# A change to a kernel

A Trainium2 kernel in raw Bass. Each change is traced through the code before it is run; then its result is given, and at the end why.

## The inputs

From the reference program:

~~~python
D_MODEL = 1024
BATCH = 1
SEQ = 512
DEPTH = 1
DEC_BATCH = 8
DEC_SEQ = 8
PAST_LEN = 2048
PAGE_SIZE = 128
HEAD_DIM = 64
N_HEADS_A = 8
N_HEADS_B = 8
D_A = N_HEADS_A * HEAD_DIM
D_B = N_HEADS_B * HEAD_DIM
DECAY_LORA = 64
AAA_LORA = 64
GATE_LORA = 128
D_FF = 2816
Q_BLOCK = 128
NORM_EPS = 1e-6
LNX_EPS = 64e-5
N_SHIFT = 3 * D_A + DECAY_LORA + AAA_LORA + GATE_LORA
N_IN = N_SHIFT + 3 * D_B + N_HEADS_B + 2 * D_MODEL
kernel_name = "rwkv7_fox_gated_hybrid_step"
_drawn_inputs = setup_inputs
def setup_inputs(seed: int = 0) -> dict:
    key = jax.random.key(seed)
    ks = iter(jax.random.split(key, 64))
    f32 = jnp.float32
    nrm = lambda shape, scale: scale * jax.random.normal(next(ks), shape, f32)
    L = DEPTH
    n_pages = PAST_LEN // PAGE_SIZE
    n_pool = (DEC_BATCH * n_pages * 5) // 4
    d_in = D_MODEL ** -0.5
    inp = {}
    inp["x_prompt"] = nrm((BATCH, SEQ, D_MODEL), 1.0)
    inp["x_sample"] = nrm((DEC_BATCH, DEC_SEQ, D_MODEL), 1.0)
    inp["cache_k"] = nrm((L, n_pool, PAGE_SIZE, N_HEADS_B, HEAD_DIM), 1.0)
    inp["cache_v"] = nrm((L, n_pool, PAGE_SIZE, N_HEADS_B, HEAD_DIM), 1.0)
    inp["cache_logf"] = jax.nn.log_sigmoid(3.0 + nrm((L, n_pool, PAGE_SIZE, N_HEADS_B), 0.5))
    inp["state_wkv"] = nrm((L, DEC_BATCH, N_HEADS_A, HEAD_DIM, HEAD_DIM), 0.1)
    inp["state_shift"] = nrm((L, DEC_BATCH, N_SHIFT), 1.0)
    perm = jax.random.permutation(next(ks), n_pool)
    inp["page_table"] = perm[:DEC_BATCH * n_pages].reshape(DEC_BATCH, n_pages).astype(jnp.int32)
    gain = lambda n: 1.0 + nrm((L, n), 0.05)
    inp["ffn1_norm"] = gain(D_MODEL)
    inp["ffn1_wg"] = nrm((L, D_MODEL, D_FF), d_in)
    inp["ffn1_wu"] = nrm((L, D_MODEL, D_FF), d_in)
    inp["ffn1_wd"] = nrm((L, D_FF, D_MODEL), D_FF ** -0.5)
    inp["mix_norm"] = gain(D_MODEL)
    inp["w_in"] = nrm((L, D_MODEL, N_IN), d_in)
    inp["shift_mu"] = jax.random.uniform(next(ks), (L, N_SHIFT), f32)
    inp["rwkv_w0"] = -2.0 + nrm((L, D_A), 1.0)
    inp["rwkv_w2"] = nrm((L, DECAY_LORA, D_A), 0.5 * DECAY_LORA ** -0.5)
    inp["rwkv_a0"] = nrm((L, D_A), 0.1)
    inp["rwkv_a2"] = nrm((L, AAA_LORA, D_A), 0.5 * AAA_LORA ** -0.5)
    inp["rwkv_g2"] = nrm((L, GATE_LORA, D_A), GATE_LORA ** -0.5)
    inp["rwkv_k_k"] = 0.85 + nrm((L, D_A), 0.05)
    inp["rwkv_k_a"] = 1.0 + nrm((L, D_A), 0.05)
    inp["rwkv_r_k"] = nrm((L, N_HEADS_A, HEAD_DIM), 0.1)
    inp["rwkv_lnx_w"] = gain(D_A)
    inp["rwkv_lnx_b"] = nrm((L, D_A), 0.02)
    inp["fox_b_f"] = 3.0 + nrm((L, N_HEADS_B), 0.5)
    inp["fox_q_norm"] = gain(HEAD_DIM)
    inp["fox_k_norm"] = gain(HEAD_DIM)
    inp["w_o_a"] = nrm((L, D_A, D_MODEL), D_A ** -0.5)
    inp["w_o_b"] = nrm((L, D_B, D_MODEL), D_B ** -0.5)
    inp["w_out"] = nrm((L, D_MODEL, D_MODEL), d_in)
    inp["ffn2_norm"] = gain(D_MODEL)
    inp["ffn2_wg"] = nrm((L, D_MODEL, D_FF), d_in)
    inp["ffn2_wu"] = nrm((L, D_MODEL, D_FF), d_in)
    inp["ffn2_wd"] = nrm((L, D_FF, D_MODEL), D_FF ** -0.5)
    return inp
def setup_inputs(seed=0):
    import zlib
    import numpy as np
    out = dict(_drawn_inputs(seed))
    spreads = {}
    factors = {'cache_logf': 7.542,
     'rwkv_lnx_w': 4.458,
     'rwkv_lnx_b': 8.0,
     'fox_q_norm': 8.0,
     'ffn2_norm': 3.044}
    for name, (base, spread) in spreads.items():
        noise = np.random.default_rng([zlib.crc32(name.encode()), seed]).standard_normal(out[name].shape)
        drawn = base * np.exp(spread * noise) if base else spread * noise
        out[name] = __import__('jax').numpy.asarray(drawn.astype(out[name].dtype))
    for name, factor in factors.items():
        out[name] = (out[name] * factor).astype(out[name].dtype)
    return out
~~~

## The kernel

This version passes the check below. Parts that the changes do not touch are left out, as marked.

~~~python
from contextlib import ExitStack
import numpy as np
import concourse.bass as bass
from concourse import mybir
F32 = mybir.dt.float32
F32R = mybir.dt.float32r
I32 = mybir.dt.int32
ACT = mybir.ActivationFunctionType
ALU = mybir.AluOpType
AX = mybir.AxisListType
P = 128
D = 1024
DK = D // P
SEQ = 512
NB, NT = 8, 8
TOK = SEQ + NB * NT
HALF = TOK // 2
DH = 64
NH = 8
FT = NH * DH // P
D_FF = 2816
UP = (12, 10)
N_SH = 14
N_P = 27
N_GATE = 16
# ... lines 26 to 44 left out
CCOL, N_CCOL = columns(CC_COLS)
CCOL2, N_CCOL2 = columns(CC2_COLS)
PCOL, N_PCOL = columns(PC_COLS)
class Tile:
    def __init__(self, first, i, j):
        self.n = 4 * i + j
        self.t = first + self.n
        self.slot = (first + j) % 4
        self.pair = (first + j) % 2
        self.use = i + (first + j) // 4
        self.couple = 2 * i + j // 2
        self.twin = j // 2 % 2
        self.odd = j % 2
        self.turn = i
def tiles(eng, first, count):
    turns = count // 4
    if turns > 1:
        with eng.Fori(0, turns) as i:
            for j in range(4):
                yield Tile(first, i, j)
    elif turns:
        for j in range(4):
            yield Tile(first, 0, j)
    for j in range(count % 4):
        yield Tile(first, turns, j)
class Chain:
    def __init__(self, eng, sem):
        self.eng, self.sem, self.n, self.turn, self.inside = eng, sem, 0, None, 0
# ... lines 73 to 77 left out
        self.before, self.per, self.n, self.turn = self.n, per, 0, i * per + self.n
    def end(self, turns):
        assert self.n == self.per, (self.sem, self.n, self.per)
        self.n, self.turn = self.before + turns * self.per, None
class Semaphores:
    def __init__(self, nc):
        self.nc, self.held = nc, []
    def __call__(self, name):
        self.held.append(self.nc.alloc_semaphore(name=name))
# ... lines 87 to 89 left out
    def __exit__(self, kind, error, trace):
        if kind is None:
            self.nc.clear_and_free_semaphores(self.held)
            self.nc.all_engine_barrier()
class Dense:
    def __init__(self, sems, nc):
        self.nc = nc
        sem = sems
        self.landed = [sem(f"w_landed{s}") for s in range(4)]
        self.rounded = sem("w_rounded")
        self.split_done = sem("w_split")
        self.mm_done = sem("w_multiplied")
        self.evacuated = sem("w_evacuated")
        self.t = 0
    def buffers(self, ctx, tag, k=SLOTK, raw=None):
        nc = self.nc
        sb = lambda n, s, d: ctx.enter_context(nc.sbuf_tensor(n, s, d))
        self.raw = sb("w_raw" + tag, [P, 4, k, P], F32) if raw is None else raw
        self.wh = sb("w_hi" + tag, [P, 2, k, P], F32R)
        self.wl = sb("w_lo" + tag, [P, 2, k, P], F32R)
        self.ps = ctx.enter_context(nc.psum_tensor("ps" + tag, [P, 4, 2, 512], F32))
    def stage(self, count):
        first, self.t = self.t, self.t + count
        return first, count
    def seed(self, sp):
        sp.nop().then_inc(self.split_done, 4)
        sp.nop().then_inc(self.mm_done, 4)
        sp.nop().then_inc(self.evacuated, 4)
    def load(self, sp, st, kn, src):
        for x in tiles(sp, *st):
            sp.wait_ge(self.split_done, x.t + 1)
# ... lines 121 to 159 stand in the diff
        self.y = sb("n_y", [P, 2, TOK])
        self.squared, self.added, self.summed, self.meaned = sem("n_squared"), sem("n_added"), sem("n_summed"), sem("n_meaned")
        self.rooted, self.inverted, self.spread = sem("n_rooted"), sem("n_inverted"), sem("n_spread")
        self.scaled, self.high, self.split = sem("n_scaled"), sem("n_high"), sem("n_split")
    def act(self, act):
        nc = self.nc
# ... lines 166 to 183 stand in the diff
        for j, (at, lo, hi) in enumerate(self.BLOCKS):
# ... lines 185 to 194 stand in the diff
            if k:
                dve.wait_ge(self.added, k)
                nc.vector.tensor_tensor(self.sum[:], self.sum[:], self.sq[:, k % 2], ALU.add).then_inc(self.added, 1)
            else:
# ... lines 199 to 220 stand in the diff
        dense.buffers(ctx, tag)
# ... lines 222 to 242 stand in the diff
                down = w_down[half]
                dense.load(sp, stages[2 * half + 1], n, lambda t: down[bass.ds(t, 1)].rearrange("a p k n -> p (a k) n"))
            if store is not None:
                sp.wait_ge(y_added, 2 + 2 * DK)
# ... lines 247 to 260 stand in the diff
                    act.wait_ge(dense.mm_done, t.t + 5)
                    if not t.odd:
                        act.wait_ge(hid_split, before[half] + t.couple + 1)
                    buf, func = ((gate, ACT.Silu), (up, ACT.Copy))[t.odd]
                    nc.scalar.activation(halves(buf[:, t.twin]), dense.out(t), func).then_inc(dense.evacuated, 1)
                for t in tiles(act, *stages[2 * half + 1]):
                    act.wait_ge(dense.mm_done, t.t + 5)
                    act.wait_ge(y_added, DK * half + t.n + 1)
                    nc.scalar.activation(halves(y[:, t.odd]), dense.out(t), ACT.Copy, scale=0.5)\
                        .then_inc(dense.evacuated, 1)
        @block.gpsimd
# ... lines 272 to 278 stand in the diff
                for t in tiles(pool, *stages[2 * half]):
                    if not t.odd:
                        continue
                    pool.wait_ge(dense.evacuated, t.t + 5)
                    c = before[half] + t.couple
                    k, b = bass.ds(t.couple, 1), slice(t.twin, t.twin + 1)
                    nc.gpsimd.tensor_tensor(up[:, b], gate[:, b], up[:, b], ALU.mult).then_inc(hid_link, 1)
                    pool.wait_ge(hid_link, 2 * c + 1)
                    nc.gpsimd.tensor_copy(hh[:, k], up[:, b]).then_inc(hid_link, 1)
                    pool.wait_ge(hid_link, 2 * c + 2)
                    nc.gpsimd.tensor_tensor(hl[:, k], up[:, b], hh[:, k].bitcast(F32), ALU.subtract)\
                        .then_inc(hid_split, 1)
                for t in tiles(pool, *stages[2 * half + 1]):
                    pool.wait_ge(dense.evacuated, t.t + 5)
                    xn = x[:, bass.ds(t.n, 1)]
# ... lines 294 to 306 stand in the diff
        sem = sems
# ... lines 308 to 314 stand in the diff
        plain, gates = dense.stage(N_P), dense.stage(N_GATE)
        block = ctx.enter_context(nc.Block())
        @block.sync
        def _(sp):
            sp.dma_start(x_dram, x[:]).then_inc(x_saved, 16)
            dense.load(sp, plain, DK, lambda n: w_in[bass.ds(n, 1)].rearrange("a p k n -> p (a k) n"))
            dense.load(sp, gates, DK, lambda n: w_in[N_P:][bass.ds(n, 1)].rearrange("a p k n -> p (a k) n"))
            sp.wait_ge(x_saved, 16)
        @block.gpsimd
        def _(pool):
            for s in gate_stored:
                pool.nop().then_inc(s, 16)
            pool.dma_start(table[:], table_dram).then_inc(table_in, 16)
            nc.gpsimd.memset(past[0:64, 0:1], 0.0)
            pool.wait_ge(table_in, 16)
            for b in range(NB):
                with pool.Fori(0, PAGES) as j:
                    page = pool.value_load(table[0:1, bass.ds(PAGES * b + PAGES - 1 - j, 1)], min_val=0, max_val=NPOOL - 1)
                    pool.dma_start(past[NH * b:NH * b + NH, bass.ds(1 + j * PAGE, PAGE)],
                                   logf_dram[bass.ds(page, 1)].rearrange("a h n -> (a h) n")).then_inc(past_in, 16)
# ... lines 335 to 342 stand in the diff
            norm.act(act)
            for t in tiles(act, *plain):
                act.wait_ge(dense.mm_done, t.t + 5)
                out = pb[:, bass.ds(t.n, 1)].rearrange("p a (h n) -> p (a h) n", h=2)
                nc.scalar.activation(out, dense.out(t), ACT.Copy).then_inc(dense.evacuated, 1)
            for t in tiles(act, *gates):
                act.wait_ge(dense.mm_done, t.t + 5)
                act.wait_ge(gate_stored[t.odd], 16 * t.couple + 16)
                nc.scalar.activation(halves(gate[:, t.odd]), dense.out(t), ACT.Sigmoid).then_inc(dense.evacuated, 1)
                act.wait_ge(dense.evacuated, t.t + 5)
                act.dma_start(gates_dram[bass.ds(t.n, 1)].rearrange("a p n -> p (a n)"), gate[:, t.odd])\
                   .then_inc(gate_stored[t.odd], 16)
            for s in gate_stored:
                act.wait_ge(s, 16 * (N_GATE // 2) + 16)
# ... lines 357 to 364 stand in the diff
def prepare(sems, nc, pb, C, keep, past, dram):
    with ExitStack() as ctx:
        sb = lambda n, s, d=F32: ctx.enter_context(nc.sbuf_tensor(n, s, d))
        sem = sems
        ps = ctx.enter_context(nc.psum_tensor("c_ps", [P, 4, 2, 512], F32))
        c2 = sb("c_c2", [P, N_CCOL2])
        K = lambda name, rows=P: c2[0:rows, CCOL2[name]:CCOL2[name] + CC2_COLS[name]]
        lora = sb("c_lora", [P, 512])
# ... lines 373 to 377 left out
        st = sb("c_st", [24, TOK])
# ... lines 379 to 384 left out
        loaded, mixed, shifted, lora_act = sem("c_loaded"), sem("c_mixed"), sem("c_shifted"), sem("c_lora_act")
# ... lines 386 to 391 left out
        block = ctx.enter_context(nc.Block())
        @block.sync
        def _(sp):
            sp.dma_start(lora[:], dram["lora"]).then_inc(loaded, 16)
            sp.dma_start(shift[:], dram["shift_in"]).then_inc(loaded, 16)
            sp.dma_start(c2[:], dram["c2"]).then_inc(loaded, 16)
# ... lines 398 to 408 left out
        def _(dve):
# ... lines 410 to 415 left out
            for a, n in ((LW0, 2), (K0, 4), (R0, 4), (V0, 4)):
# ... lines 417 to 423 left out
                for i in range(n):
                    last = nc.vector.scalar_tensor_tensor(p[:, i], d[:, i], par("mu", a + i), p[:, i], ALU.mult, ALU.add)
                link(last)
                dve.nop().then_inc(mixed, 1)
            for ft in range(FT):
                last = nc.vector.tensor_scalar(kk[:, ft], pb[:, K0 + ft], par("kk", ft), -1.0, ALU.mult, ALU.mult)
# ... lines 430 to 458 left out
            for i in range(12):
                dve.wait_ge(spread, i + 1)
                src = ps[:, i % 4, :, 0:HALF]
# ... lines 462 to 487 left out
        def _(act):
# ... lines 489 to 498 left out
            for i in range(12):
                if i >= 2:
                    act.wait_ge(sq_used, i - 1)
                src = pb[:, FQ0 + i] if i < 8 else kk[:, i - 8]
# ... lines 503 to 515 left out
        def _(pe):
# ... lines 517 to 554 left out
class Rwkv:
    TR, BANKS = 3, 2
    def __init__(self, ctx, sems, nc, tag, T, levels, pb, C, keep, buf, sample):
        self.nc, self.T, self.levels, self.pb, self.C, self.keep, self.sample = nc, T, levels, pb, C, keep, sample
        self.bank, self.cc, self.e1, self.e3, self.ar = buf["bank"], buf["cc"], buf["e1"], buf["e3"], buf["ar"]
        self.bf, self.kf, self.vf, self.bt, self.kt, self.vt = (buf[n] for n in ("bf", "kf", "vf", "bt", "kt", "vt"))
        self.ntg, self.nkg, self.x, self.xt, self.tt = (buf[n] for n in ("ntg", "nkg", "x", "xt", "tt"))
        self.rs, self.us = buf["rs"], buf["us"]
# ... lines 563 to 568 left out
        sem = lambda n: sems(n + tag)
        self.gram_heads = 512 // (2 * T)
        self.rounds = 3 + 2 * (NH // self.gram_heads)
        self.centred, self.exped, self.shifted, self.ready = sem("rw_centred"), sem("rw_exped"), sem("rw_shifted"), sem("rw_ready")
        self.v_copied, self.mm, self.ev = sem("rw_v_copied"), sem("rw_mm"), sem("rw_evacuated")
# ... lines 574 to 582 left out
    def heads(self, g):
        first = g % (NH // self.gram_heads)
# ... lines 585 to 593 left out
    def dve_operands(self, dve, c):
# ... lines 595 to 608 left out
        else:
            first = keep["mexp"][:, 2, :, bass.ds(c, 1)]
# ... lines 611 to 616 left out
    def pe_gram(self, pe, c, n):
# ... lines 618 to 625 left out
        bank = self.bank[n % 2]
        if n < self.TR:
            src = (self.bf, self.kf, self.vf)[n]
            for f in range(FT):
                mm = nc.tensor.transpose(bank[0:T, f * P:f * P + P], src[:, f, 0:T], self.C["ident"])
        else:
            g = n - self.TR
            src = self.bf if g < NH // gh else self.kf
# ... lines 634 to 645 left out
        bank = self.bank[n % 2]
# ... lines 647 to 687 left out
    def dve_t(self, dve, c, level, bt):
        T = self.T
        mask = self.C["lev"][0:T, level * P:level * P + T][:, None, :].broadcast_to([T, 4, T])
        src = self.bank[bt].rearrange("p (h m) -> p h m", h=4)[0:T, :, 0:T]
        dve.wait_ge(self.t_mm[bt], c * self.levels + level + 1)
        self.nc.vector.tensor_tensor(self.view(self.tt, bt), src, mask, ALU.mult).then_inc(self.t_ev[bt], 1)
    def dve_xt(self, dve, c, level, bt):
        T, L = self.T, self.levels
        src = self.bank[bt].rearrange("p (h m) -> p h m", h=4)[0:T, :, 0:T]
# ... lines 697 to 704 left out
        src = self.bank[bt].rearrange("p (h m) -> p h m", h=4)[0:self.T, :, 0:self.T]
# ... lines 706 to 762 left out
        src = self.bank[0][:, 0:FT * DH].rearrange("p (f v) -> p f v", f=FT)
# ... lines 764 to 843 left out
        src = self.bank[f % 2].rearrange("p (b v) -> p b v", b=NB)
# ... lines 845 to 850 left out
    def __init__(self, ctx, sems, nc, pb, C, keep, banks):
        self.nc, self.pb, self.C, self.keep = nc, pb, C, keep
        sb = lambda n, s, d=F32: ctx.enter_context(nc.sbuf_tensor(n, s, d))
        sem = sems
        self.b_s, self.b_t, self.b_o = banks
        self.q, self.k, self.v = sb("fp_q", [P, SEQ], F32), sb("fp_k", [P, SEQ]), sb("fp_v", [P, SEQ])
        self.sel, self.bias, self.vt = sb("fp_sel", [NH, 2, P]), sb("fp_bias", [P, 2, SEQ]), sb("fp_vt", [P, 4, P])
        self.s, self.p, self.pt = sb("fp_s", [P, 2, SEQ]), sb("fp_p", [P, 2, SEQ]), sb("fp_pt", [P, 2, 4, P])
        self.nm, self.rsum = sb("fp_nm", [P, 8]), sb("fp_rsum", [P, 8])
        self.copied, self.masked, self.bias_mm, self.bias_ev = sem("fp_copied"), sem("fp_masked"), sem("fp_bias_mm"), sem("fp_bias_ev")
        self.causal, self.vt_mm, self.vt_ev = sem("fp_causal"), sem("fp_vt_mm"), sem("fp_vt_ev")
        self.s_mm, self.s_ev, self.maxed, self.exped = sem("fp_s_mm"), sem("fp_s_ev"), sem("fp_maxed"), sem("fp_exped")
        self.inverted, self.p_done, self.t_mm, self.t_ev, self.o_mm, self.o_ev = (
            sem("fp_inverted"), sem("fp_p_done"), sem("fp_t_mm"), sem("fp_t_ev"), sem("fp_o_mm"), sem("fp_o_ev"))
# ... lines 865 to 965 left out
        self.nc, self.pb, self.C, self.keep, self.dram = nc, pb, C, keep, dram
        sb = lambda n, s, d=F32: ctx.enter_context(nc.sbuf_tensor(n, s, d))
        sem = sems
# ... lines 969 to 991 left out
    def load(self, sp, c):
        sp.wait_ge(self.t_mm, 5 * c + 1)
        later = self.dram["later"][bass.ds(2 * NH * c, 2 * NH)]
        sp.dma_start(self.s[:, 0:PAST], later[:, None, :].broadcast_to([2 * NH, NT, PAST])).then_inc(self.bias_in, 16)
        for buf, used, landed, src in ((self.kr, self.k_used, self.k_in, "keys"), (self.vr, self.v_used, self.v_in, "values")):
            with sp.Fori(0, 2 * PAGES // self.RING) as i:
                for n in range(self.RING):
                    j, k = n // 2, n % 2
                    at = 2 * PAGES * c + PAGES * k + PAGES - 1 - j - self.RING // 2 * i
                    page = sp.value_load(self.table[0:1, bass.ds(at, 1)], min_val=0, max_val=NPOOL - 1)
                    sp.wait_ge(used, 2 * PAGES * c + self.RING * i + n + 1)
                    sp.dma_start(buf[:, n], self.dram[src][bass.ds(page, 1)].rearrange("a p n -> p (a n)"))\
                      .then_inc(landed[n], 16)
# ... lines 1005 to 1036 left out
        bank = self.ring[(5 + q) % 2]
# ... lines 1038 to 1065 left out
        bank = self.ring[g % 2]
# ... lines 1067 to 1083 left out
        nc, bank, pages = self.nc, self.ring[(5 + q) % 2], self.pages(q)
# ... lines 1085 to 1141 left out
def mix(nc, pb, C, keep, past, spare, dram):
    with Semaphores(nc) as sems, ExitStack() as ctx:
        sb = lambda n, s, d=F32: ctx.enter_context(nc.sbuf_tensor(n, s, d))
        sem = sems
        bank = [ctx.enter_context(nc.psum_tensor(f"m_bank{i}", [P, 512], F32)) for i in range(8)]
# ... lines 1147 to 1149 left out
        buf = dict(bank=[bank[0][:], bank[1][:]], e1=early[0][:, 0], e3=early[0][:, 1], bf=early[1][:, 0], kf=early[1][:, 1],
                   cc=early[2][:, 0], vf=early[2][:, 1], tt=late[0], xt=late[1], x=late[2],
# ... lines 1152 to 1158 left out
        block = ctx.enter_context(nc.Block())
        @block.sync
        def _(sp):
            fs.load_table(sp)
            with sp.Fori(0, NCH) as c:
                fs.load(sp, c)
            sp.wait_ge(chunk.done, 1 + NCH)
            sp.dma_start(dram["state_prompt"], buf["s"][:]).then_inc(out, 16)
            sp.wait_ge(out, 16)
        @block.gpsimd
        def _(pool):
            fs.seed(pool)
            with pool.Fori(0, NCH) as c:
                for step, n in TURN:
                    if step == "operands":
                        chunk.pool_v(pool, c)
                    if step == "fp_copy":
                        fp.pool(pool, c)
        @block.vector
        def _(dve):
# ... lines 1179 to 1215 left out
        def _(act):
# ... lines 1217 to 1240 left out
        def _(pe):
# ... lines 1242 to 1278 left out
    with Semaphores(nc) as sems, ExitStack() as ctx:
        sb = lambda n, s, d=F32: ctx.enter_context(nc.sbuf_tensor(n, s, d))
        sem = sems
        bank = [ctx.enter_context(nc.psum_tensor(f"s_bank{i}", [P, 512], F32)) for i in range(2)]
        T = NB * NT
        buf = dict(bank=[bank[0][:], bank[1][:]],
                   cc=sb("sw_cc", [P, FT, T]), e1=sb("sw_e1", [P, FT, T]), e3=sb("sw_e3", [P, FT, T]),
# ... lines 1286 to 1289 left out
                   rs=sb("sw_rs", [P, 512]), us=sb("sw_us", [P, 512]), s0=sb("sw_s0", [P, FT, NB, DH]),
# ... lines 1291 to 1294 left out
        block = ctx.enter_context(nc.Block())
        @block.sync
        def _(sp):
            sp.dma_start(buf["s0"][:], dram["state_in"]).then_inc(sample.s_loaded, 16)
            sp.wait_ge(sample.done, 1 + FT)
            sp.dma_start(dram["state_sample"], buf["s0"][:]).then_inc(out, 16)
            sp.wait_ge(out, 16)
        @block.gpsimd
        def _(pool):
            sample.pool_v(pool, 0)
        @block.vector
        def _(dve):
            sample.seed(dve)
            sample.dve_operands(dve, 0)
            for n in range(sample.rounds):
                sample.dve_gram(dve, 0, n)
            for level in range(3):
                for bt in range(2):
                    sample.dve_t(dve, 0, level, bt)
                for bt in range(2):
                    sample.dve_xt(dve, 0, level, bt)
            dve.wait_ge(sample.s_loaded, 16)
            sample.dve_sample(dve)
        @block.scalar
        def _(act):
            sample.act_exps(act, 0)
            for level in range(2):
                for bt in range(2):
                    sample.act_x(act, 0, level, bt)
            sample.act_sample(act)
        @block.tensor
        def _(pe):
            for n in range(sample.rounds):
                sample.pe_gram(pe, 0, n)
            for level in range(3):
                for bt in range(2):
                    sample.pe_level(pe, 0, level, bt)
                for bt in range(2):
                    sample.pe_level_xt(pe, 0, level, bt)
                if level < 2:
                    for bt in range(2):
                        sample.pe_level_x(pe, 0, level, bt)
            sample.pe_sample(pe)
def finish_mixers(sems, nc, pb, C, dram, ya, yb):
    with ExitStack() as ctx:
        sb = lambda n, s, d=F32: ctx.enter_context(nc.sbuf_tensor(n, s, d))
        sem = sems
        ps = ctx.enter_context(nc.psum_tensor("d_ps", [P, 4, 2, 512], F32))
# ... lines 1343 to 1345 left out
        loaded, sum_mm, mean_ev, mean_mm, centred = sem("d_loaded"), sem("d_sum_mm"), sem("d_mean_ev"), sem("d_mean_mm"), sem("d_centred")
        squared, sq_mm, rooted, inverted = sem("d_squared"), sem("d_sq_mm"), sem("d_rooted"), sem("d_inverted")
        spread, used, high, low, v_link = sem("d_spread"), sem("d_used"), sem("d_high"), sem("d_low"), sem("d_v_link")
        sel8 = C["sel8"].rearrange("p (f h) -> p f h", f=FT)
        selt8 = C["selt8"][0:NH].rearrange("p (f n) -> p f n", f=FT)
        cut = lambda half: slice(half * HALF, half * HALF + HALF)
        y = lambda f: pb[:, R0 + f]
        block = ctx.enter_context(nc.Block())
        @block.sync
        def _(sp):
            sp.dma_start(g2[:], dram["g2"]).then_inc(loaded, 16)
        @block.tensor
        def _(pe):
# ... lines 1359 to 1375 left out
            for f in range(FT):
                for n in range(3):
# ... lines 1378 to 1380 left out
                    src = ((selt8[:, f], rstd), (selt8[:, f], rk8), (g2[:, f * P:f * P + P], pb[:, LG0]))[n]
# ... lines 1382 to 1385 left out
        def _(act):
# ... lines 1387 to 1402 left out
        def _(pool):
            for f in range(FT):
                pool.wait_ge(high, f + 1)
                nc.gpsimd.tensor_tensor(yb[1][:, f], pb[:, FQ0 + f], yb[0][:, f].bitcast(F32), ALU.subtract)
            for f in range(FT):
                pool.wait_ge(high, FT + f + 1)
                nc.gpsimd.tensor_tensor(ya[1][:, f], y(f), ya[0][:, f].bitcast(F32), ALU.subtract).then_inc(low, 1)
        @block.vector
        def _(dve):
            for f in range(FT):
                dve.wait_ge(mean_mm, f + 1)
                nc.vector.tensor_tensor(halves(y(f)), halves(y(f)), ps[:, f, :, 0:HALF], ALU.subtract).then_inc(centred, 1)
# ... lines 1415 to 1417 left out
            for f in range(FT):
                bank = lambda n: ps[:, (3 * f + n) % 4, :, 0:HALF]
                dve.wait_ge(spread, 3 * f + 1)
                link(nc.vector.scalar_tensor_tensor(halves(y(f)), halves(y(f)), par("lnw", f), bank(0), ALU.mult, ALU.mult))
                dve.nop().then_inc(used, 1)
                dve.wait_ge(spread, 3 * f + 2)
                link(nc.vector.tensor_tensor(halves(bonus[:, f % 2]), halves(pb[:, V0 + f]), bank(1), ALU.mult))
                dve.nop().then_inc(used, 1)
                link(nc.vector.scalar_tensor_tensor(y(f), y(f), par("lnb", f), bonus[:, f % 2], ALU.add, ALU.add))
                dve.wait_ge(spread, 3 * f + 3)
                link(nc.vector.tensor_tensor(halves(y(f)), halves(y(f)), bank(2), ALU.mult))
                link(dve.nop())
                dve.nop().then_inc(used, 1)
def merge(sems, nc, dense, x, pb, dram, ya, yb, w_o, w_out):
    with ExitStack() as ctx:
        sb = lambda n, s, d=F32: ctx.enter_context(nc.sbuf_tensor(n, s, d))
        sem = sems
        raw = pb[:, 0:8].rearrange("p i n -> p (i n)")[:, 0:4 * DK * P].rearrange("p (s k n) -> p s k n", s=4, k=DK)
        gates = pb[:, 8:12].rearrange("p (b a) n -> p b a n", b=2)
        prod = pb[:, 12:16].rearrange("p (b a) n -> p b a n", b=2)
        y = pb[:, 16:18]
# ... lines 1439 to 1489 stand in the diff
                xn = x[:, bass.ds(t.n, 1)]
                nc.gpsimd.tensor_tensor(xn, y[:, t.odd:t.odd + 1], xn, ALU.add).then_inc(y_added, 1)
        @block.tensor
        def _(pe):
            def branch(t):
# ... lines 1495 to 1502 stand in the diff
        dense = Dense(Semaphores(nc), nc)
        cc, pars = sb("t_consts", [P, N_CCOL]), sb("t_params", [P, N_PCOL])
        ones, minus, eps = sb("t_ones", [P, P]), sb("t_minus", [P, P]), sb("t_eps", [P, 2])
        x = sb("t_x", [P, DK, TOK])
        C = {n: cc[:, CCOL[n]:CCOL[n] + w] for n, w in CC_COLS.items()}
# ... lines 1508 to 1514 stand in the diff
                nc.vector.memset(ones[:], 1.0)
                nc.vector.memset(minus[:], -1.0)
                nc.vector.memset(eps[:, 0:1], NORM_EPS)
                nc.vector.memset(eps[:, 1:2], LNX_EPS)
# ... lines 1519 to 1530 stand in the diff
        with ExitStack() as mid:
            pb = mid.enter_context(nc.sbuf_tensor("t_pb", [P, N_P, TOK], F32))
            past = mid.enter_context(nc.sbuf_tensor("t_past", [P, PAST + 64], F32))
            with Semaphores(nc) as sems:
                project(sems, nc, dense, x, gain("n2"), C, a["w_in"], pb, gates, x_saved, past, a["table"], a["logf"])
            with ExitStack() as kept:
                kb = lambda n, s: kept.enter_context(nc.sbuf_tensor("k_" + n, s, F32))
                keep = {n: kb(n, s) for n, s in dict(
# ... lines 1539 to 1541 left out
                with Semaphores(nc) as sems:
                    prepare(sems, nc, pb, C, keep, past, dict(later=later, lora=a["lora"], shift_in=a["shift"], c2=a["c2"], v_out=o["v"],
                                                        k_out=o["k"], shift_out=o["shift"], logf_out=o["logf"]))
                mix(nc, pb, C, keep, past, x, dict(later=later, table=a["table"], keys=a["keys"], values=a["values"], state_in=a["state"],
# ... lines 1546 to 1548 left out
            with Semaphores(nc) as sems:
                finish_mixers(sems, nc, pb, C, dict(g2=a["g2"]), ya, yb)
            with Semaphores(nc) as sems:
                merge(sems, nc, dense, x, pb, dict(gates=gates, x_saved=x_saved), ya, yb, a["w_o"], a["w_out"])
        with Semaphores(nc) as sems:
            ffn(sems, nc, dense, "_2", x, gain("n3"), C, a["up2"], [a["down2a"], a["down2b"]],
                store=lambda sp, s: (sp.dma_start(o["x"], x[:]).then_inc(s, 16), sp.wait_ge(s, 16)))
# ... lines 1556 to 1588 left out
def kernel(x_prompt, x_sample, cache_k, cache_v, cache_logf, state_wkv, state_shift, page_table,
# ... lines 1590 to 1610 left out
    put("w_o", np.stack([weight_tiles(A(w_o_a)[0]), weight_tiles(A(w_o_b)[0])], 1).reshape(2 * DK, P, FT, P))
# ... lines 1612 to 1628 left out
    c1, c2 = constants()
    put("c1", c1)
    put("c2", c2)
    outs = dict(x=(P, DK, TOK), k=(P, FT, TOK), v=(P, FT, TOK), logf=(NH, TOK), shift=(P, N_SH, 1 + NB),
# ... lines 1633 to 1644 left out
    sp = r["state_prompt"].reshape(2, DH, FT, 1, DH).transpose(3, 2, 0, 4, 1).reshape(1, 1, NH, DH, DH)
# ... lines 1646 to 1649 left out
~~~

## The check

Each version is built for the chip and then run in the instruction-level simulator with its race detector on. The run must end, and the outputs must be finite and agree with the reference within bounds. A version can fail by a data race, a semaphore race, a deadlock, NaN or inf, wrong values, a read of memory that it has not written, or a refusal by the build. The simulator fills memory that was never written with NaN and refuses most reads of bytes that still belong to an earlier tile.

## Change 1, to the kernel above

~~~diff
--- before.py
+++ after.py
@@ -121,39 +121,56 @@
             sp.dma_start(self.raw[:, x.slot, 0:kn], src(x.n)).then_inc(self.landed[x.slot], 16)
     def split(self, dve, st, kn):
         for x in tiles(dve, *st):
-            dve.wait_ge(self.landed[x.slot], 16 * x.use + 16)
-            dve.wait_ge(self.mm_done, x.t + 3)
-            hi, lo, raw = self.wh[:, x.pair, 0:kn], self.wl[:, x.pair, 0:kn], self.raw[:, x.slot, 0:kn]
-            self.nc.vector.tensor_copy(hi, raw).then_inc(self.rounded, 1)
-            dve.wait_ge(self.rounded, x.t + 1)
-            self.nc.vector.tensor_tensor(lo, raw, hi.bitcast(F32), ALU.subtract).then_inc(self.split_done, 1)
-    def multiply(self, pe, st, groups):
-        for x in tiles(pe, *st):
+            self.split_tile(dve, x, kn)
+    def split_tile(self, dve, x, kn):
+        dve.wait_ge(self.landed[x.slot], 16 * x.use + 16)
+        dve.wait_ge(self.mm_done, x.t + 3)
+        hi, lo, raw = self.wh[:, x.pair, 0:kn], self.wl[:, x.pair, 0:kn], self.raw[:, x.slot, 0:kn]
+        self.nc.vector.tensor_copy(hi, raw).then_inc(self.rounded, 1)
+        dve.wait_ge(self.rounded, x.t + 1)
+        self.nc.vector.tensor_tensor(lo, raw, hi.bitcast(F32), ALU.subtract).then_inc(self.split_done, 1)
+    def multiply(self, pe, st, operands, lead=0, ready=None):
+        ahead = [Tile(st[0], 0, j) for j in range(lead)]
+        for x in ahead:
             pe.wait_ge(self.split_done, x.t + 5)
             pe.wait_ge(self.evacuated, x.t + 1)
-            for out, k0, operands in groups(x):
-                for half in range(2):
-                    cut = slice(half * HALF, (half + 1) * HALF)
-                    for k, (hi, lo) in enumerate(operands):
-                        wh, wl = self.wh[:, x.pair, k0 + k], self.wl[:, x.pair, k0 + k]
-                        self.nc.tensor.matmul(out(half), wh, hi[:, cut], start=k == 0, stop=False)
-                        self.nc.tensor.matmul(out(half), wh, lo[:, cut], start=False, stop=False)
-                        last = self.nc.tensor.matmul(out(half), wl, hi[:, cut], start=False,
-                                                     stop=k == len(operands) - 1)
+        if lead:
+            kn = len(operands(ahead[0]))
+            for k in range(kn):
+                ready(k)
+                for x in ahead:
+                    for half in range(2):
+                        last = self.products(x, half, k, kn, operands(x)[k])
+                    if k == kn - 1:
+                        last.then_inc(self.mm_done, 1)
+        for x in tiles(pe, st[0] + lead, st[1] - lead):
+            pe.wait_ge(self.split_done, x.t + 5)
+            pe.wait_ge(self.evacuated, x.t + 1)
+            ops = operands(x)
+            for half in range(2):
+                for k, pair in enumerate(ops):
+                    last = self.products(x, half, k, len(ops), pair)
             last.then_inc(self.mm_done, 1)
+    def products(self, x, half, k, kn, pair):
+        hi, lo = (a[:, half * HALF:(half + 1) * HALF] for a in pair)
+        wh, wl, out = self.wh[:, x.pair, k], self.wl[:, x.pair, k], self.ps[:, x.slot, half, 0:HALF]
+        self.nc.tensor.matmul(out, wh, hi, start=k == 0, stop=False)
+        self.nc.tensor.matmul(out, wh, lo, start=False, stop=False)
+        return self.nc.tensor.matmul(out, wl, hi, start=False, stop=k == kn - 1)
     def whole(self, hi, lo, kn):
-        ops = [(hi[:, k], lo[:, k]) for k in range(kn)]
-        return lambda x: [(lambda half: self.ps[:, x.slot, half, 0:HALF], 0, ops)]
+        return lambda x: [(hi[:, k], lo[:, k]) for k in range(kn)]
     def out(self, x):
         return self.ps[:, x.slot, :, 0:HALF]
 def halves(ap):
     return ap.rearrange("p (h n) -> p h n", h=2)
 class Norm:
     BLOCKS = [(j * P, j * P, j * P + P) for j in range(SEQ // P)] + [(TOK - P, SEQ, TOK)]
-    def __init__(self, ctx, sems, nc, tag, x, gain, consts, nh, nl, ps):
+    def __init__(self, ctx, sems, nc, tag, x, gain, consts, nh, nl, dense, loaded=None):
+        self.loaded = loaded
         sb = lambda n, s, d=F32: ctx.enter_context(nc.sbuf_tensor(n + tag, s, d))
         sem = lambda n: sems(n + tag)
-        self.nc, self.x, self.gain, self.consts, self.nh, self.nl, self.ps = nc, x, gain, consts, nh, nl, ps
+        self.nc, self.x, self.gain, self.consts, self.nh, self.nl = nc, x, gain, consts, nh, nl
+        self.row, self.means = dense.ps[:, (dense.t + 2) % 4], dense.ps[:, (dense.t + 3) % 4, 0]
         self.sq = sb("n_sq", [P, 2, TOK])
         self.sum = sb("n_sum", [P, TOK])
         self.rs = sb("n_rs", [P, 8])
@@ -166,18 +183,22 @@
         for k in range(DK):
             if k >= 2:
                 act.wait_ge(self.added, k - 1)
+            if self.loaded is not None and k % 4 == 0:
+                act.wait_ge(self.loaded["x"][k // 4], 16)
             nc.scalar.activation(self.sq[:, k % 2], self.x[:, k], ACT.Square).then_inc(self.squared, 1)
         act.wait_ge(self.meaned, 1)
-        nc.scalar.activation(self.rs[:, 0:5], self.ps[:, 0, 0, 0:5], ACT.Sqrt, scale=1.0 / D,
+        nc.scalar.activation(self.rs[:, 0:5], self.means[:, 0:5], ACT.Sqrt, scale=1.0 / D,
                              bias=self.consts["eps"]).then_inc(self.rooted, 1)
         for k in range(DK):
             act.wait_ge(self.scaled, k + 1)
             nc.scalar.activation(self.nh[:, k], self.y[:, k % 2], ACT.Copy).then_inc(self.high, 1)
     def pe(self, pe):
         nc = self.nc
+        if self.loaded is not None:
+            pe.wait_ge(self.loaded["rest"], 32)
         pe.wait_ge(self.summed, 1)
         for j, (a, _, _) in enumerate(self.BLOCKS):
-            mm = nc.tensor.matmul(self.ps[:, 0, 0, j:j + 1], self.sum[:, a:a + P],
+            mm = nc.tensor.matmul(self.means[:, j:j + 1], self.sum[:, a:a + P],
                                   self.consts["ones"][:, 0:1], start=True, stop=True)
         mm.then_inc(self.meaned, 1)
         pe.wait_ge(self.inverted, 1)
@@ -185,10 +206,10 @@
             for a, b in ((lo, min(hi, HALF)), (max(lo, HALF), hi)):
                 if b > a:
                     h, o = divmod(a, HALF)
-                    mm = nc.tensor.matmul(self.ps[:, 1, h, o:o + b - a], self.rs[:, j:j + 1].broadcast_to([P, P]),
+                    mm = nc.tensor.matmul(self.row[:, h, o:o + b - a], self.rs[:, j:j + 1].broadcast_to([P, P]),
                                           self.consts["ident"][:, a - at:b - at], start=True, stop=True)
         mm.then_inc(self.spread, 1)
-    def dve(self, dve):
+    def dve(self, dve, dense, st):
         nc = self.nc
         for k in range(DK):
             dve.wait_ge(self.squared, k + 1)
@@ -199,22 +220,28 @@
                 nc.vector.tensor_copy(self.sum[:], self.sq[:, 0]).then_inc(self.added, 1)
         dve.wait_ge(self.added, DK)
         dve.nop().then_inc(self.summed, 1)
+        dense.split(dve, (st[0], 1), DK)
         dve.wait_ge(self.rooted, 1)
         nc.vector.reciprocal(self.rs[:, 0:5], self.rs[:, 0:5]).then_inc(self.inverted, 1)
+        dense.split(dve, (st[0] + 1, 1), DK)
+        if self.loaded is not None:
+            dve.wait_ge(self.loaded["rest"], 32)
         dve.wait_ge(self.spread, 1)
         for k in range(DK):
             if k >= 2:
                 dve.wait_ge(self.split, k - 1)
             nc.vector.scalar_tensor_tensor(halves(self.y[:, k % 2]), halves(self.x[:, k]), self.gain[:, k:k + 1],
-                                           self.ps[:, 1, :, 0:HALF], ALU.mult, ALU.mult).then_inc(self.scaled, 1)
+                                           self.row[:, :, 0:HALF], ALU.mult, ALU.mult).then_inc(self.scaled, 1)
             if k:
                 self.low(dve, k - 1)
         self.low(dve, DK - 1)
+    def wait(self, pe):
+        return lambda k: pe.wait_ge(self.split, k + 1)
     def low(self, dve, k):
         dve.wait_ge(self.high, k + 1)
         self.nc.vector.tensor_tensor(self.nl[:, k], self.y[:, k % 2], self.nh[:, k].bitcast(F32),
                                      ALU.subtract).then_inc(self.split, 1)
-def ffn(sems, nc, dense, tag, x, gain, consts, w_up, w_down, load_first=None, store=None):
+def ffn(sems, nc, dense, tag, x, gain, consts, w_up, w_down, loaded=None, store=None):
     with ExitStack() as ctx:
         sb = lambda n, s, d=F32: ctx.enter_context(nc.sbuf_tensor(n + tag, s, d))
         sem = lambda n: sems(n + tag)
@@ -222,21 +249,16 @@
         nh, nl = sb("f_nh", [P, DK, TOK], F32R), sb("f_nl", [P, DK, TOK], F32R)
         hh, hl = sb("f_hh", [P, UP[0], TOK], F32R), sb("f_hl", [P, UP[0], TOK], F32R)
         gate, up, y = sb("f_gate", [P, 2, TOK]), sb("f_up", [P, 2, TOK]), sb("f_y", [P, 2, TOK])
-        norm = Norm(ctx, sems, nc, tag, x, gain, consts, nh, nl, dense.ps)
+        norm = Norm(ctx, sems, nc, tag, x, gain, consts, nh, nl, dense, loaded)
         hid_link, hid_split, y_added = sem("hid_link"), sem("hid_split"), sem("y_added")
-        x_loaded, x_stored = sem("x_loaded"), sem("x_stored")
+        x_stored = sem("x_stored")
         stages = []
         for n in UP:
             stages += [dense.stage(2 * n), dense.stage(DK)]
         before = [0, UP[0]]
-        def wait_x(eng):
-            if load_first is not None:
-                eng.wait_ge(x_loaded, load_first.count)
         block = ctx.enter_context(nc.Block())
         @block.sync
         def _(sp):
-            if load_first is not None:
-                load_first(sp, x_loaded)
             for half, n in enumerate(UP):
                 src = w_up[2 * before[half]:2 * before[half] + 2 * n]
                 dense.load(sp, stages[2 * half], DK, lambda t: src[bass.ds(t, 1)].rearrange("a p k n -> p (a k) n"))
@@ -247,14 +269,13 @@
                 store(sp, x_stored)
         @block.vector
         def _(dve):
-            wait_x(dve)
-            norm.dve(dve)
+            norm.dve(dve, dense, stages[0])
             for half, n in enumerate(UP):
-                dense.split(dve, stages[2 * half], DK)
+                first, count = stages[2 * half]
+                dense.split(dve, (first, count) if half else (first + 2, count - 2), DK)
                 dense.split(dve, stages[2 * half + 1], n)
         @block.scalar
         def _(act):
-            wait_x(act)
             norm.act(act)
             for half, n in enumerate(UP):
                 for t in tiles(act, *stages[2 * half]):
@@ -272,7 +293,6 @@
         def _(pool):
             pool.nop().then_inc(hid_split, 2)
             pool.nop().then_inc(y_added, 2)
-            wait_x(pool)
             for half, n in enumerate(UP):
                 if half:
                     pool.wait_ge(dense.mm_done, stages[2][0] + 4)
@@ -294,13 +314,11 @@
                     nc.gpsimd.tensor_tensor(xn, y[:, t.odd:t.odd + 1], xn, ALU.add).then_inc(y_added, 1)
         @block.tensor
         def _(pe):
-            wait_x(pe)
             norm.pe(pe)
-            pe.wait_ge(norm.split, DK)
             for half, n in enumerate(UP):
-                dense.multiply(pe, stages[2 * half], dense.whole(nh, nl, DK))
-                pe.wait_ge(hid_split, 2 + before[half] + n)
-                dense.multiply(pe, stages[2 * half + 1], dense.whole(hh, hl, n))
+                dense.multiply(pe, stages[2 * half], dense.whole(nh, nl, DK), 0 if half else 2, norm.wait(pe))
+                dense.multiply(pe, stages[2 * half + 1], dense.whole(hh, hl, n), 1,
+                               lambda k: pe.wait_ge(hid_split, 2 + before[half] + k + 1))
 def project(sems, nc, dense, x, gain, consts, w_in, pb, gates_dram, x_dram, past, table_dram, logf_dram):
     with ExitStack() as ctx:
         sb = lambda n, s, d=F32: ctx.enter_context(nc.sbuf_tensor(n, s, d))
@@ -308,7 +326,7 @@
         dense.buffers(ctx, "_p")
         nh, nl = sb("p_nh", [P, DK, TOK], F32R), sb("p_nl", [P, DK, TOK], F32R)
         gate = sb("p_gate", [P, 2, TOK])
-        norm = Norm(ctx, sems, nc, "_p", x, gain, consts, nh, nl, dense.ps)
+        norm = Norm(ctx, sems, nc, "_p", x, gain, consts, nh, nl, dense)
         gate_stored = [sem("gate_stored0"), sem("gate_stored1")]
         table = sb("p_table", [1, NB * PAGES], I32)
         x_saved, table_in, past_in = sem("x_saved"), sem("p_table_in"), sem("p_past_in")
@@ -335,8 +353,8 @@
             pool.wait_ge(past_in, 16 * NB * PAGES)
         @block.vector
         def _(dve):
-            norm.dve(dve)
-            dense.split(dve, plain, DK)
+            norm.dve(dve, dense, plain)
+            dense.split(dve, (plain[0] + 2, plain[1] - 2), DK)
             dense.split(dve, gates, DK)
         @block.scalar
         def _(act):
@@ -357,8 +375,7 @@
         @block.tensor
         def _(pe):
             norm.pe(pe)
-            pe.wait_ge(norm.split, DK)
-            dense.multiply(pe, plain, dense.whole(nh, nl, DK))
+            dense.multiply(pe, plain, dense.whole(nh, nl, DK), 2, norm.wait(pe))
             dense.multiply(pe, gates, dense.whole(nh, nl, DK))
 RK0 = 12
 R0, K0, V0, LW0, LG0, FQ0, FK0, FV0, FF0 = 0, 4, 8, 12, 13, 14, 18, 22, 26
@@ -1439,51 +1456,59 @@
         dense.buffers(ctx, "_m", DK, raw)
         mh, ml = sb("e_mh", [P, DK, TOK], F32R), sb("e_ml", [P, DK, TOK], F32R)
         x_in, gate_in = sem("e_x_in"), [sem("e_gate_in0"), sem("e_gate_in1")]
-        m_link, merged, high, y_added = sem("e_m_link"), sem("e_merged"), sem("e_high"), sem("e_y_added")
+        added, merged, high, y_added = sem("e_added"), sem("e_merged"), sem("e_high"), sem("e_y_added")
         outs, proj = dense.stage(2 * DK), dense.stage(DK)
         block = ctx.enter_context(nc.Block())
         @block.sync
         def _(sp):
+            dense.load(sp, outs, FT, lambda n: w_o[bass.ds(n, 1)].rearrange("a p k n -> p (a k) n"))
             sp.dma_start(x[:], dram["x_saved"]).then_inc(x_in, 16)
-            dense.load(sp, outs, FT, lambda n: w_o[bass.ds(n, 1)].rearrange("a p k n -> p (a k) n"))
             dense.load(sp, proj, DK, lambda n: w_out[bass.ds(n, 1)].rearrange("a p k n -> p (a k) n"))
         @block.vector
         def _(dve):
-            dense.split(dve, outs, FT)
-            dense.split(dve, proj, DK)
+            def product(slot, i, twin, odd):
+                dve.wait_ge(gate_in[twin], 16 * i + 16)
+                nc.vector.tensor_tensor(halves(prod[:, twin, odd]), dense.ps[:, slot, :, 0:HALF],
+                                        halves(gates[:, twin, odd]), ALU.mult).then_inc(dense.evacuated, 1)
+            dense.split(dve, (outs[0], 2), FT)
+            turns = DK // 2 - 1
+            with dve.Fori(0, turns) as i:
+                for j in range(4):
+                    t = Tile(outs[0] + 2, i, j)
+                    dense.split_tile(dve, t, FT)
+                    product((t.slot + 2) % 4, i, j // 2, j % 2)
+            for j in range(4):
+                t = Tile(outs[0] + 2, turns, j)
+                dense.split_tile(dve, t, FT if j < 2 else DK)
+                product((t.slot + 2) % 4, turns, j // 2, j % 2)
+            dense.split(dve, (proj[0] + 2, proj[1] - 2), DK)
         @block.scalar
         def _(act):
-            for t in tiles(act, *outs):
-                if not t.odd:
-                    act.wait_ge(merged, t.couple + 1)
-                    src = dram["gates"].rearrange("(a n) p m -> n p a m", a=2)
-                    act.dma_start(gates[:, t.twin], src[bass.ds(t.couple, 1)].rearrange("o p a m -> p (o a) m"))\
-                       .then_inc(gate_in[t.twin], 16)
-                act.wait_ge(dense.mm_done, t.t + 5)
-                nc.scalar.activation(halves(prod[:, t.twin, t.odd]), dense.out(t), ACT.Copy).then_inc(dense.evacuated, 1)
+            src = dram["gates"].rearrange("(a n) p m -> n p a m", a=2)
+            for n in range(DK + 2):
+                if n >= 2:
+                    act.wait_ge(added, n - 1)
+                    nc.scalar.activation(mh[:, n - 2], prod[:, n % 2, 0], ACT.Copy).then_inc(high, 1)
+                if 2 <= n < DK:
+                    act.wait_ge(merged, n - 1)
+                if n < DK:
+                    act.dma_start(gates[:, n % 2], src[n]).then_inc(gate_in[n % 2], 16)
             for t in tiles(act, *proj):
                 act.wait_ge(dense.mm_done, t.t + 5)
                 act.wait_ge(y_added, t.n + 1)
                 nc.scalar.activation(halves(y[:, t.odd]), dense.out(t), ACT.Copy).then_inc(dense.evacuated, 1)
         @block.gpsimd
         def _(pool):
-            pool.nop().then_inc(merged, 2)
             pool.nop().then_inc(y_added, 2)
-            for t in tiles(pool, *outs):
-                if not t.odd:
-                    continue
-                n, b = t.couple, t.twin
-                pool.wait_ge(dense.evacuated, t.t + 5)
-                pool.wait_ge(gate_in[b], 16 * t.turn + 16)
-                nc.gpsimd.tensor_tensor(prod[:, b], prod[:, b], gates[:, b], ALU.mult).then_inc(m_link, 1)
-                pool.wait_ge(m_link, 3 * n + 1)
-                one = prod[:, b, 0:1]
-                nc.gpsimd.tensor_tensor(one, one, prod[:, b, 1:2], ALU.add).then_inc(m_link, 1)
-                pool.wait_ge(m_link, 3 * n + 2)
-                nc.gpsimd.tensor_copy(mh[:, bass.ds(n, 1)], one).then_inc(m_link, 1)
-                pool.wait_ge(m_link, 3 * n + 3)
-                nc.gpsimd.tensor_tensor(ml[:, bass.ds(n, 1)], one, mh[:, bass.ds(n, 1)].bitcast(F32), ALU.subtract)\
-                    .then_inc(merged, 1)
+            with pool.Fori(0, DK // 2) as i:
+                for b in range(2):
+                    n = 2 * i + b
+                    pool.wait_ge(dense.evacuated, outs[0] + 2 * n + 6)
+                    one = prod[:, b, 0:1]
+                    nc.gpsimd.tensor_tensor(one, one, prod[:, b, 1:2], ALU.add).then_inc(added, 1)
+                    pool.wait_ge(high, n + 1)
+                    nc.gpsimd.tensor_tensor(ml[:, bass.ds(n, 1)], one, mh[:, bass.ds(n, 1)].bitcast(F32), ALU.subtract)\
+                        .then_inc(merged, 1)
             pool.wait_ge(x_in, 16)
             for t in tiles(pool, *proj):
                 pool.wait_ge(dense.evacuated, t.t + 5)
@@ -1495,8 +1520,7 @@
                 hi, lo = yb if t.odd else ya
                 return dense.whole(hi, lo, FT)(t)
             dense.multiply(pe, outs, branch)
-            pe.wait_ge(merged, 2 + DK)
-            dense.multiply(pe, proj, dense.whole(mh, ml, DK))
+            dense.multiply(pe, proj, dense.whole(mh, ml, DK), 1, lambda k: pe.wait_ge(merged, k + 1))
 def build(nc, a, o):
     with ExitStack() as top:
         sb = lambda n, s, d=F32: top.enter_context(nc.sbuf_tensor(n, s, d))
@@ -1508,7 +1532,8 @@
         C["par"] = lambda n, i=0, rows=P: pars[0:rows, PCOL[n] + i:PCOL[n] + i + 1]
         C.update(ones=ones[:], minus=minus[:], eps=eps[:, 0:1], lnx_eps=eps[0:NH, 1:2])
         gain = lambda n: pars[:, PCOL[n]:PCOL[n] + DK]
-        started = nc.alloc_semaphore(name="t_started")
+        loaded = dict(x=[nc.alloc_semaphore(name="t_x0_in"), nc.alloc_semaphore(name="t_x1_in")],
+                      rest=nc.alloc_semaphore(name="t_rest_in"))
         with nc.Block() as block:
             @block.vector
             def _(dve):
@@ -1519,12 +1544,15 @@
             @block.sync
             def _(sp):
                 dense.seed(sp)
-                sp.dma_start(pars[:], a["params"]).then_inc(started, 16)
-                sp.dma_start(x[:], a["x"]).then_inc(started, 16)
-                sp.dma_start(cc[:], a["c1"]).then_inc(started, 16)
-                sp.wait_ge(started, 48)
+                for part in range(2):
+                    k = slice(DK // 2 * part, DK // 2 * part + DK // 2)
+                    sp.dma_start(x[:, k], a["x"][:, k]).then_inc(loaded["x"][part], 16)
+            @block.scalar
+            def _(act):
+                act.dma_start(pars[:], a["params"]).then_inc(loaded["rest"], 16)
+                act.dma_start(cc[:], a["c1"]).then_inc(loaded["rest"], 16)
         with Semaphores(nc) as sems:
-            ffn(sems, nc, dense, "_1", x, gain("n1"), C, a["up1"], [a["down1a"], a["down1b"]])
+            ffn(sems, nc, dense, "_1", x, gain("n1"), C, a["up1"], [a["down1a"], a["down1b"]], loaded)
         gates = nc.dram_tensor("gates_saved", [N_GATE, P, TOK], F32, kind="Internal").ap()
         later = nc.dram_tensor("later_saved", [NB * NH, PAST], F32, kind="Internal").ap()
         x_saved = nc.dram_tensor("x_saved", [P, DK, TOK], F32, kind="Internal").ap()
~~~

### Trace

1. Hunks in order.
- `Dense.split` is cut into `split_tile`. `multiply` takes `operands`, `lead`, `ready` and runs `lead` tiles k-outermost through `products`.
- `Norm.__init__`: `row` and `means` move from PSUM slots 1 and 0 to slots `(dense.t + 2) % 4` and `(dense.t + 3) % 4`; `loaded` is added.
- `Norm.act`, `pe`, `dve`: waits on `loaded`, new PSUM views, two tile splits inside the norm, and `wait`.
- `ffn`: `wait_x` and `load_first` go. The up stage leads by 2 in half 0, the down stage by 1 in both.
- `project`: `plain` leads by 2.
- `merge`: x reload after the `outs` loads; DVE multiplies PSUM by gates and increments `evacuated`; ACT loads gates and writes `mh`; Pool adds and writes `ml`; `added` replaces `m_link`; `proj` leads by 1.
- `build`: x in two DMAs, pars and cc on ACT's queue, three semaphores instead of `started`.

2. Tile arithmetic. Stage firsts are 0, 24, 32, 52 (ffn 1), 60 and 87 (project), 103 and 119 (merge), 127, 151, 159, 179 (ffn 2). `Tile(first, i, j)` gives t = first+4i+j, slot t%4, pair t%2, use t//4. Does shifting the first by 2 break this? Tile 105 is `Tile(105,0,0)`: slot 1, use 26. The loader's `Tile(103,0,2)` also gives slot 1, use 105//4 = 26. They agree. Neither `split` nor `multiply` reads `x.n`, and `outs`, whose operands depend on `odd`, has lead 0.

3. Counts: (2, 22) is five loop turns plus 2; (62, 25) is six plus 1; (25, 7) is one static turn plus `Tile(25,1,j)` for j = 0..2, t = 29..31. None is skipped or repeated.

4. Lead path, ffn 1. `split_done` is seeded with 4, so `x.t + 5` means tile t is split. Tiles 0 and 1 are split inside `norm.dve`, before its `rooted` and `spread` waits. Their `mm_done` waits, 3 and 4, are met by the seed. SP's first loads wait for `split_done` 1 to 4, also seeded. PE therefore gets both weight tiles without needing its own later matmuls.

5. `ready(k)` waits `norm.split >= k+1`. `low(k)` increments it after waiting `high >= k+1`, so `nh[:, k]` and `nl[:, k]` are both written. For k = 0, 3 and 7 the waits are 1, 4 and 8, of 8 increments. At k = 7 each lead tile's last matmul increments `mm_done`, tile 0 then tile 1. The Trainium skill says matmuls complete in program order, so the counts keep their meaning.

6. Do open accumulation groups clear each other? Tile 0 uses slot 0, halves 0 and 1; tile 1 uses slot 1. `[P,4,2,512]` in fp32 gives each half a 2 KiB bank, so four groups sit in four banks. A start flag clears only its own bank by the skill's PSUM page, so the interleaving is sound.

7. Does a lead tile meet `row` or `means`? Lead slots are 0,1 with row 2 and means 3 (ffn 1 and project, since 60%4 = 0); for first 127 they are 3,0 with row 1 and means 2. Norm is constructed before `dense.stage`, so `dense.t` is the first. DVE reads row while PE writes other banks. Tile first+2 overwrites row only after `ready(7)`: split 8 follows high 8, which follows scaled 8, the last row read. Means is read before `rooted`, and tile first+3 comes later still. Closed.

8. DVE after the norm splits tile 2 with `mm_done >= 5`, tile 0's product. PE reaches it with norm semaphores and waits that need no split past tile 1. No cycle.

9. Down lead. `hid_split` is seeded with 2 and counts couples. In half 0, k = 0, 6, 11 wait for 3, 9, 14; in half 1, k = 0, 9 wait for 15, 24. Couple c adds its increment on the `hl` subtraction, after the `hh` copy was waited for. In half 0 Pool needs only up tiles' evacuation, which PE finished issuing. The first down tile, 24, waits `evacuated >= 25`, tile 20, which ACT gives after Pool's couple 8. No dependence returns to tile 24. Half 1's rewrite of `hh` waits `mm_done >= 36`, all 32 tiles done.

10. Start-up loads. Who orders each reader? ACT waits `x[0]` at k = 0 and `x[1]` at k = 4, covering chunks 0-3 and 4-7. DVE reads `self.x` after eight `squared`, hence after both. `gain` sits in pars and `ident` in cc: DVE and PE each wait `rest >= 32`, the full sum of two DMAs. `eps` comes from DVE's memset, and ACT's Sqrt follows DVE through `meaned`. Pool first touches x after down evacuation, behind all norm reads. The removed `wait_x` calls had no supplier left to cover, since ffn 1 passed no `load_first`.

11. Merge, DVE. After tiles 103 and 104, turn (i,j) splits 105+4i+j and multiplies slot `(t.slot + 2) % 4`. For 105 that is slot 3, which is 103%4. Does anything order this PSUM read after PE? `split_tile(105)` waits `mm_done >= 108`, and 103+5 = 108. Middle trip (1,2): split 111 waits 114; product reads slot 1, tile 109, whose completion is 114. Tail: splits 117, 118 with FT and 119, 120 with DK; products 115..118. `split(121, 6)` finishes the stage. All 16 products occur once, each before PE's t+4 overwrite waits `evacuated >= t+5`.

12. Gates and `prod` reuse. Couple c uses twin c%2 and waits `gate_in[c%2]` for 16(c//2)+16: couple 0 for 16, couple 3 for 32, couple 7 for 64. ACT sends four DMAs per semaphore, each after `merged >= n-1`, so couple n-2 is wholly consumed: by DVE (evacuated), ACT (`high`) and Pool. The old DMA has thus landed and been waited for, and `prod` is free when gate n lands.

13. ACT trips: n = 0, 1 issue only; n = 2 waits `added` 1, writes `mh[0]` from prod twin 0, waits `merged` 1, issues gate 2; n = 9 waits `added` 8 and writes `mh[7]`. Pool for couple 0 waits `evacuated >= 109`, tile 104 done; for couple 7, 123. It adds, waits `high` n+1, subtracts. The same-engine read of `one` is ordered through `added` and `high`. For tile 107's product the chain is gate 2, merged 1, high 1, added 1, products 103 and 104: no return edge.

14. Can two engines' `evacuated` increments race? ACT increments for 119 only after `added` 8, which follows `evacuated` 123, all DVE increments. Ordered.

15. `proj` lead: tile 119 waits split 124 and evacuated 120, then `merged` 1..8. Split 120 waits 123, tile 118, already issued. Slot 3 belonged to tile 115, while DVE may read slots 1 and 2. Unseeded `merged` fits both k+1 and n-1.

16. SP issues the x reload after the sixteenth `outs` load, whose wait is `split_done >= 119`, tile 114. Pool waits `x_in` before adding. `proj` loads follow without a wait on x.

17. Legality: the product has one PSUM input and SBUF output, shapes `[128,2,288]` throughout; Pool sees SBUF only; `src[n]` and `gates[:, n % 2]` are both `[128,2,576]`. The a-index matches odd (gate rows n and 8+n). No SBUF or PSUM buffer grows. The net semaphore gain during the unprinted mixer code is two; its total cannot be formed.

18. Weighing: no fault follows from the printed lines. The riskiest access is DVE's PSUM read of tile t-2 without its own matmul wait; `dve.wait_ge(self.mm_done, x.t + 3)` in the preceding `split_tile` closes it. The forecast is a pass, with unseen semaphore totals the small remainder.

Verdict before the run: it passes the check (chance of passing: 92 in 100).

### Result

The version passed the check.

## Why change 1 passed

A near version failed with a data race:

~~~text
PsumBankConflict: PSUM bank conflict (core 0): PE WRITE(ps_1) and the earlier DVE READ(ps_1) both use PSUM bank 2, partitions 0-31, and nothing orders them: the earlier instruction is DVE instruction #21 and engine PE is only synchronized with DVE instructions through #20.
[cut]
~~~

From that version to this one (the hunks that bear on the fault; 4 others are left out):

~~~diff
--- before.py
+++ after.py
@@ -166,9 +166,10 @@
 class Norm:
     BLOCKS = [(j * P, j * P, j * P + P) for j in range(SEQ // P)] + [(TOK - P, SEQ, TOK)]
-    def __init__(self, ctx, sems, nc, tag, x, gain, consts, nh, nl, ps, loaded=None):
+    def __init__(self, ctx, sems, nc, tag, x, gain, consts, nh, nl, dense, loaded=None):
         self.loaded = loaded
         sb = lambda n, s, d=F32: ctx.enter_context(nc.sbuf_tensor(n + tag, s, d))
         sem = lambda n: sems(n + tag)
-        self.nc, self.x, self.gain, self.consts, self.nh, self.nl, self.ps = nc, x, gain, consts, nh, nl, ps
+        self.nc, self.x, self.gain, self.consts, self.nh, self.nl = nc, x, gain, consts, nh, nl
+        self.row, self.means = dense.ps[:, (dense.t + 2) % 4], dense.ps[:, (dense.t + 3) % 4, 0]
         self.sq = sb("n_sq", [P, 2, TOK])
         self.sum = sb("n_sum", [P, TOK])
@@ -206,5 +207,5 @@
                 if b > a:
                     h, o = divmod(a, HALF)
-                    mm = nc.tensor.matmul(self.ps[:, 1, h, o:o + b - a], self.rs[:, j:j + 1].broadcast_to([P, P]),
+                    mm = nc.tensor.matmul(self.row[:, h, o:o + b - a], self.rs[:, j:j + 1].broadcast_to([P, P]),
                                           self.consts["ident"][:, a - at:b - at], start=True, stop=True)
         mm.then_inc(self.spread, 1)
@@ -231,5 +232,5 @@
                 dve.wait_ge(self.split, k - 1)
             nc.vector.scalar_tensor_tensor(halves(self.y[:, k % 2]), halves(self.x[:, k]), self.gain[:, k:k + 1],
-                                           self.ps[:, 1, :, 0:HALF], ALU.mult, ALU.mult).then_inc(self.scaled, 1)
+                                           self.row[:, :, 0:HALF], ALU.mult, ALU.mult).then_inc(self.scaled, 1)
             if k:
                 self.low(dve, k - 1)
@@ -249,5 +250,5 @@
         hh, hl = sb("f_hh", [P, UP[0], TOK], F32R), sb("f_hl", [P, UP[0], TOK], F32R)
         gate, up, y = sb("f_gate", [P, 2, TOK]), sb("f_up", [P, 2, TOK]), sb("f_y", [P, 2, TOK])
-        norm = Norm(ctx, sems, nc, tag, x, gain, consts, nh, nl, dense.ps, loaded)
+        norm = Norm(ctx, sems, nc, tag, x, gain, consts, nh, nl, dense, loaded)
         hid_link, hid_split, y_added = sem("hid_link"), sem("hid_split"), sem("y_added")
         x_stored = sem("x_stored")
~~~

The easiest place to break is the interleaving of `norm.dve` with the lead tiles. `ready(0)` needs only `split` at 1. DVE then still has to read the broadcast row for k = 2 to 7.

In the near version that row was `self.ps[:, 1, :, 0:HALF]`. In ffn 1, lead tile 1 also writes slot 1, whose half 0 is bank 2. This fits the message: PE WRITE(ps_1) against an earlier DVE READ(ps_1) on bank 2, with PE synchronized one DVE instruction short. The DVE instruction is likely the k = 2 `scalar_tensor_tensor`, because `low(0)` comes just before it and lets PE start.

Here `self.row, self.means = dense.ps[:, (dense.t + 2) % 4], dense.ps[:, (dense.t + 3) % 4, 0]` puts row in slot 2 and means in slot 3 for firsts 0 and 60, whose leads use slots 0 and 1. For first 127 the leads use 3 and 0, row 1, means 2. Tile first+2 reaches row's slot only after `ready(7)`, which follows the last row read.

The deciding rule is in the message and on the PSUM skill page: two engines' accesses to one bank and quadrant need an order. In the kernel before the change, `pe.wait_ge(norm.split, DK)` gave that order.

On a chip. No chip run of this version is shown, and a pass in the simulator leaves that open.

The trace in hindsight. The forecast was right. Step 7 decided it: it recomputed lead, row and means slots for firsts 0, 60 and 127 and closed row's reuse through `ready(7)`. Step 18 ranks another access as riskiest, and its quoted wait does close that one.

Step 12 is false in "each after `merged >= n-1`". The guard is `if 2 <= n < DK`, so six of the eight gate DMAs wait, and the first on each semaphore goes out unguarded. That is harmless, since couples 0 and 1 have no predecessor in `prod` or `gates`; step 13 has it right.

The semaphore total in steps 17 and 18 rested on left-out lines, and the passing build settles that doubt.

To carry over. When a matmul stage is made to start while another engine is still normalising its operands, list every PSUM bank that engine still reads after the first release, and check for each starting tile index that no lead tile writes one of them.
